# A change to a kernel

A Trainium2 kernel in raw Bass. Each change is traced through the code before it is run; then its result is given, and at the end why.

## The inputs

From the reference program:

~~~python
D_MODEL = 1024
BATCH = 1
SEQ = 512
DEPTH = 1
A_WIDTH = 256
A_GROUPS = 4
A_GDIM = A_WIDTH // A_GROUPS
CHUNK = 128
B_WIDTH = 256
POOL_WINDOWS = (2, 4, 8, 16)
B_GROUPS = len(POOL_WINDOWS)
B_GDIM = B_WIDTH // B_GROUPS
C_HEADS = 4
C_HEAD_DIM = 64
C_VDIM = 2 * C_HEAD_DIM
C_QK_WIDTH = C_HEADS * 2 * C_HEAD_DIM
C_V_WIDTH = C_HEADS * C_VDIM
Q_BLOCK = 128
N_BUCKETS = 32
MAX_EXACT = 16
MAX_DISTANCE = 128
IN_COLS = 2 * A_WIDTH + B_WIDTH + 2 * C_QK_WIDTH + C_V_WIDTH
N_BRANCH = 3
D_FF = 2816
CONV_WIDTH = 3
EPS = 1e-6
MEM_LEN = 256
A_HEADS = 8
A_HEAD_DIM = 64
A_WIDTH_2 = A_HEADS * A_HEAD_DIM
MOBA_BLOCK = 256
MOBA_TOPK = 3
G_HEADS = 4
G_WIDTH = D_MODEL - A_WIDTH_2
G_HEAD_V = G_WIDTH // G_HEADS
G_KEY_WIDTH = G_WIDTH // 2
G_HEAD_K = G_KEY_WIDTH // G_HEADS
G_GATE_RANK = 16
G_GATE_NORM = 16.0
G_CHUNK = 64
MIX_WIDTH = A_WIDTH_2 + G_WIDTH
IN_SPLITS = (A_WIDTH_2, A_WIDTH_2, A_WIDTH_2, G_KEY_WIDTH, G_KEY_WIDTH, G_WIDTH, G_GATE_RANK, G_WIDTH)
X_HEADS = 4
def setup_inputs(seed=0):
    out = dict(first_inputs(seed))
    for name, value in second_inputs(seed + 1).items():
        if name != "x":
            out[name + "_2"] = value
    return out
def setup_inputs(seed=0):
    import zlib
    import numpy as np
    out = dict(_drawn_inputs(seed))
    spreads = {}
    factors = {'b_gate': 8.0,
     'sgu_ln_g': 3.821,
     'sgu_ln_b': 8.0,
     'sgu_b': 2.968,
     'diff_lam': 6.582,
     'conv_b': 8.0,
     'b_gate_2': 2.76,
     'g_norm_2': 3.052,
     'norm_xattn_2': 8.0,
     'norm_mem_2': 7.251,
     'norm_mlp_2': 5.9}
    for name, (base, spread) in spreads.items():
        noise = np.random.default_rng([zlib.crc32(name.encode()), seed]).standard_normal(out[name].shape)
        drawn = base * np.exp(spread * noise) if base else spread * noise
        out[name] = jnp.asarray(drawn.astype(out[name].dtype))
    for name, factor in factors.items():
        out[name] = (out[name] * factor).astype(out[name].dtype)
    return out
~~~

## The kernel

This version passes the check below. Parts that the changes do not touch are left out, as marked.

~~~python
import math
import numpy as np
import concourse.bass as bass
from concourse import mybir
F32 = mybir.dt.float32
F32R = mybir.dt.float32r
U32 = mybir.dt.uint32
ALU = mybir.AluOpType
ACT = mybir.ActivationFunctionType
AX_X = mybir.AxisListType.X
P = 128
D = 1024
KT = D // P
T = 512
# ... lines 15 to 26 left out
LINE = 640
# ... lines 28 to 41 left out
M = 256
# ... lines 43 to 56 left out
CHUNK = 128
# ... lines 58 to 65 left out
    at = 0
# ... lines 67 to 74 left out
class Panel:
    def __init__(self, first, step=0, i=0):
# ... lines 77 to 79 left out
        row = first - UNITS1 if first >= P_END1 else first
# ... lines 81 to 84 left out
class Counted:
    def __init__(self, sem, before):
        self.sem, self.before = sem, before
    def at(self, n):
        return self.before + n
# ... lines 90 to 100 left out
        self.pair = PLAIN1 // 4 * (c == 0) + i
# ... lines 102 to 133 left out
class Up2:
    def __init__(self, u):
        self.index = P_FF2 + u
        self.slot = self.index % RING
        row = P_FF2 - UNITS1 + u
# ... lines 139 to 155 left out
        self.eng, self.sem, self.n, self.per, self.i = eng, sem, 0, 0, 0
# ... lines 157 to 177 left out
def semaphores(nc):
# ... lines 179 to 205 left out
    (s.pv_done, s.o_evac, s.gated, s.o_squared) = named(
        "pv_done o_evac gated o_squared")
    (s.ocol_done, s.omean_ready, s.opow_done) = named(
        "ocol_done omean_ready_rows_scaled opow_done")
# ... lines 210 to 237 left out
    (s.og_evac, s.og_squared, s.gcol_done, s.gmean_ready) = named(
        "og_evac og_squared gcol_done gmean_ready")
# ... lines 240 to 247 left out
    (s.xturned_ready, s.xpv_done, s.ox_hi, s.ox_ready) = named(
        "xturned_ready xpv_done ox_hi ox_ready")
    (s.acted2, s.act2_hi, s.act2_ready, s.final_scaled) = named(
# ... lines 251 to 257 stand in the diff
    s.load = named(" ".join(f"load{n}" for n in range(RING)))
    s.x_in = named(" ".join(f"x_raw_in{n}" for n in range(4)))
    uses = [uses_of1(h) for h in range(2)]
    sums = 2 * sum(GROUPS1) + 4 * CHUNKS1
    s.block_in1 = ([Counted(sem, 32) for sem in s.x_in],
                   [Counted(s.line_in, 32), Counted(s.lines_out, 32), Counted(s.first_in, 16), Counted(s.early_in, 64)])
    s.base_in1 = Counted(s.consts_in, 16), Counted(s.vec_in, 16)
    s.block_copied1, s.xn_ready = Counted(s.m_summed, KT), Counted(s.yab_written, 4)
    s.x_gained, s.xn_hi, s.xn_lo = Counted(s.m_hi, KT), Counted(s.m_hi, 2 * KT), Counted(s.m_ready, KT)
    s.combined1 = Counted(s.va_gelu, 1)
    s.summed1 = Counted(s.v_normed, 1)
    s.taken1 = Counted(s.ln_pow, 1)
    s.seeded1 = Counted(s.lam_exps, 1)
    s.gate_in, s.late_in = Counted(s.vec_in, 16 + 16 * uses[1]), Counted(s.consts_in, 16 + 16 * uses[0])
    s.base_in = Counted(s.consts_in, 32 + 16 * uses[0]), Counted(s.vec_in, 48 + 16 * uses[1])
    s.block_in = ([Counted(sem, 32 + 16 * uses[0]) for sem in s.x_in],
                  [Counted(sem, 16 * len(range(n, P_FF2 - UNITS1 + PLAIN2, RING))) for n, sem in enumerate(s.load)])
    s.added_in1 = named("added_in0 added_in1")
    s.added_in = [Counted(sem, 32 * n) for sem, n in zip(s.added_in1, uses)]
    s.block_copied, s.block_taken = Counted(s.tapped, FT1), Counted(s.conved, FT1)
    s.x_scaled, s.x_combined = Counted(s.gelued, FT1), Counted(s.acted, FT1)
    s.xs_hi, s.xs_ready = Counted(s.act_hi, FT1), Counted(s.act_ready, FT1)
    s.rectified = Counted(s.act_steps, 1)
    s.combined = Counted(s.va_gelu, 1 + FT1 // 2)
    s.summed = Counted(s.v_normed, 1 + sums)
    s.taken = Counted(s.ln_pow, 1 + 6 * CHUNKS1)
    s.seeded = Counted(s.lam_exps, 1 + CHUNKS1)
    s.x_turned = Counted(s.line_done, 1)
# ... lines 286 to 292 stand in the diff
def build(nc, dram, out):
    s = semaphores(nc)
    b = place(nc)
    scratch = nc.dram_tensor("bias_lines", (HEADS, P * LINE), F32).ap()
# ... lines 297 to 313 left out
KB = 1024
def place(nc):
    b = Names()
    base = (nc.sbuf_base + 31) // 32 * 32
    def at(name, offset, shape, dt=F32):
        return nc.alloc_sbuf_tensor_at(name, [P] + shape, dt, offset=base + int(offset))
    off = [112 * KB]
    def nxt(name, shape, dt=F32):
        start = off[0]
        off[0] += (4 * int(np.prod(shape)) + 31) // 32 * 32
        return at(name, start, shape, dt)
    b.x = nxt("x", [KT, T])
    b.hh = nxt("hh", [KT, T], F32R)
    b.hl = nxt("hl", [KT, T], F32R)
    b.stage = nxt("stage", [RING, D])
    b.wh = nxt("wh", [RING, D], F32R)
    b.wl = nxt("wl", [RING, D], F32R)
    b.rrow = nxt("rrow", [T])
    b.sumsq = nxt("sumsq", [T])
    b.tmp = nxt("tmp", [2, T])
    b.diag = nxt("diag", [2, T])
    b.consts = nxt("consts", [2, P])
    b.vec = nxt("vec", [NVEC])
    b.half_bg = nxt("half_bg", [24])
    b.gg = nxt("gg", [8])
    b.small = nxt("small", [96])
    b.mx = nxt("mx", [8])
    b.neg = nxt("neg", [8])
    b.sums = nxt("sums", [8])
# ... lines 343 to 348 stand in the diff
    b.qh = at("qh", R(24), [T], F32R)
    b.ql = at("ql", R(26), [T], F32R)
    b.kh = at("kh", R(28), [T], F32R)
# ... lines 352 to 370 left out
    b.poolw = at("poolw", R(74) + 4 * 4 * (T + 16), [2, 64])
    b.pool = at("pool", R(84), [2, T])
    b.onehot = at("onehot", R(96), [T])
# ... lines 374 to 380 stand in the diff
    b.ycl = at("ycl", R(24), [4, T], F32R)
    b.mh = at("mh", R(56), [8, T], F32R)
    b.ml = at("ml", R(72), [8, T], F32R)
# ... lines 384 to 413 left out
    b.gsq = at("gsq", 128 * KB, [4, T])
    parts = 128 * KB
    b.ke = at("ke", parts, [2, 2 * T])
    b.ee = at("ee", parts + 8 * KB, [2, 2 * T])
# ... lines 418 to 423 stand in the diff
    b.wgu = at("wgu", R(109), [256])
    b.yh2 = at("yh2", R(68), [KT, T], F32R)
    b.yl2 = at("yl2", R(84), [KT, T], F32R)
# ... lines 427 to 459 left out
    b.ps = nc.alloc_psum_tensor("ps", [P, 8, 512], F32)
    b.ident = b.consts[:, 0, :]
    b.ones = b.consts[:, 1, :]
# ... lines 463 to 465 left out
    b.expo = sm[:, 8:24]
    b.omean = sm[:, 24:40]
# ... lines 468 to 474 left out
    b.ln_rs = b.omean[:, 0:4]
    b.ln_var = b.omean[:, 4:8]
# ... lines 477 to 484 left out
    b.gmean = b.small2[:, 32:48]
# ... lines 486 to 531 left out
def f32(ap):
    return ap.bitcast(F32)
# ... lines 534 to 541 left out
    at = VEC[name]
    return b.vec[:, bass.ds(at + k, 1)] if not isinstance(k, int) else b.vec[:, at + k:at + k + 1]
def sync_program(nc, sp, s, b, dram, scratch, out):
# ... lines 545 to 577 left out
    def load_row(row, before):
        sp.wait_ge(s.lo_ready, before + 1)
        sp.dma_start(b.stage[:, row % RING, :], stream[row]).then_inc(s.load[row % RING], 16)
# ... lines 581 to 584 left out
    for row in range(P_UP // RING * RING, P_UP):
# ... lines 586 to 633 left out
    for row in range(start + RING, RING * lap):
        load_row(row, row + UNITS1 - RING)
# ... lines 636 to 639 left out
    for row in range(end // RING * RING, end + RING):
        load_row(row, row + UNITS1 - RING)
# ... lines 642 to 678 left out
    for t, sem, count in ((2, s.final_scaled, 1), (3, s.rows_scaled.sem, s.rows_scaled.at(1)),
                          (0, s.rows_scaled.sem, s.rows_scaled.at(2)), (1, s.final_scaled, 2)):
# ... lines 681 to 683 left out
def scalar_program(nc, act, s, b, dram, scratch, line_dram, out):
    A = nc.scalar.activation
    def AR(*args, **kw):
        act.wait_ge(s.vec_in, 16)
        return A(*args, **kw)
# ... lines 689 to 695 left out
    def x_parts(k, name, evac, sums=None):
# ... lines 697 to 700 left out
        AR(b.hh[:, k, :], b.x[:, k, :], ACT.Copy, scale=col(b, name, k)).then_inc(s.x_hi, 1)
    def x_square(k, half):
        AR(b.tmp[:, half, :], b.x[:, k, :], ACT.Square).then_inc(s.x_squared, 1)
    def row(n):
# ... lines 705 to 711 stand in the diff
    act.wait_ge(s.load[0], 16)
    A(b.wh[:, 0, half:D], b.stage[:, 0, half:D], ACT.Copy).then_inc(s.hi_ready, 1)
    act.wait_ge(s.vec_in, 16)
# ... lines 715 to 724 left out
    for t in range(TT):
        act.wait_ge(s.x_in[t], 32)
        A(b.rows[:, t, :], b.rows[:, t, :], ACT.Square, scale=1.0 / 32,
          accum_out=b.sums[:, t:t + 1]).then_inc(s.x_squared, KT // TT)
    hi(Panel(P_U + RING))
    row(1)
# ... lines 731 to 757 left out
    def gate(g, half, dst, evac):
        act.wait_ge(s.evac, evac + 1)
        bias = b.half_bg[:, g:g + 1] if isinstance(g, int) else b.half_bg[:, bass.ds(g, 1)]
        AR(dst, b.tmp[:, half, :], ACT.Tanh, bias=bias, scale=0.5).then_inc(s.gated, 1)
# ... lines 762 to 766 left out
    with act.Fori(0, 4) as i:
        act.dma_start(b.bias[:], bias_tile(scratch, i)).then_inc(s.bias_in, 16)
        act.wait_ge(s.evac, E_K + 4)
        AR(b.qh[:], b.qk[:, i, :], ACT.Copy, scale=0.125).then_inc(s.qk_hi, 1)
        AR(b.kh[:], b.qk[:, 4 + i, :], ACT.Copy).then_inc(s.qk_hi, 1)
        act.wait_ge(s.evac, E_V + 4)
        AR(b.vh[:], b.v[:, :, bass.ds(P * i, P)], ACT.Copy).then_inc(s.v_hi, 1)
# ... lines 774 to 785 left out
                    act.wait_ge(s.turned, 4 * i + kb + 1)
                    w = (TT - kb) * P
                    A(b.th[:, turned_offset(kb):turned_offset(kb) + w], b.ps[:, 5 + kb % 2, 0:w],
                      ACT.Copy).then_inc(s.turned_hi, 1)
# ... lines 790 to 803 stand in the diff
        if u == 1:
            for k in range(4):
                act.wait_ge(s.yab_written, k + 1)
                A(b.yabh[:, k, :], b.yab[:, k, :], ACT.Copy).then_inc(s.yab_hi, 1)
        if 3 <= u < 7:
            h = u - 3
            act.wait_ge(s.o_normed, h + 1)
            A(b.ych[:, h, :], b.o[:, h, :], ACT.Copy, scale=b.subln).then_inc(s.yc_hi, 1)
    act.wait_ge(s.yab_ready, 4)
    act.wait_ge(s.yc_ready, 4)
    for i in range(2):
        for u in range(4):
            hi(Panel(P_PROJ + u + RING + RING * i))
            act.wait_ge(s.m_summed, 4 * i + u + 1)
            AR(b.mh[:, 4 * i + u, :], b.tmp[:, 0, :], ACT.Copy, scale=0.5).then_inc(s.m_hi, 1)
# ... lines 819 to 864 left out
    def tap1(j, a, waits):
        act.wait_ge(s.evac, waits)
        act.wait_ge(s.acted, j - j % 2)
        AR(b.cb[:, a, :], b.gb[:, a, :], ACT.Identity, bias=col(b, "conv_b", j),
           scale=col(b, "conv2", j)).then_inc(s.tapped, 1)
# ... lines 870 to 893 left out
    def gain_x(k):
        m, j = divmod(k, 2)
        tokens = lambda ap: ap.rearrange("p (h c) -> p h c", h=2)
        AR(b.xn[j][:, 0:2, m, :], tokens(b.x[:, k, :]), ACT.Copy,
           scale=col(b, "ffn_norm_g", k)).then_inc(s.x_gained.sem, 1)
# ... lines 899 to 906 left out
    def x11_parts():
        act.wait_ge(s.panel_done, Up1(PLAIN1 - 1).index + 1)
        act.wait_ge(s.xn_lo.sem, s.xn_lo.at(XN_LO.index("X11T") + 1))
        high, low = xn_parts(b, "X11")
        A(high, f32(b.x11h[:]), ACT.Copy).then_inc(s.xn_hi.sem, 1)
# ... lines 912 to 939 left out
    for c in range(CHUNKS1):
        for i in range(GROUPS1[c]):
# ... lines 942 to 945 left out
            pair = own.pair - 1 if i or c == 0 else None
# ... lines 947 to 989 left out
    def next_hi(k):
        AR(b.hh[:, k, :], b.x[:, k, :], ACT.Copy, scale=b.gg[:, k:k + 1]).then_inc(s.x_hi, 1)
    def next_squares(n, k):
        if n > 4:
            act.wait_ge(s.sums, 18 + n - 2)
        AR(b.sq1[:, n % 4, :] if n else b.sumsq[:], b.x[:, k, :], ACT.Square).then_inc(s.x_squared, 1)
        if n > 4:
            act.wait_ge(s.sums2, n - 2)
        AR(b.sq2[:, n % 4, :] if n else b.sum2[:], b.x[:, k, :], ACT.Square,
           scale=col(b, "final_norm_g", k)).then_inc(s.x_second, 1)
# ... lines 1000 to 1015 left out
def bias_tile(scratch, h):
    row = scratch[h, P - 1:P - 1 + (LINE - 1) * P]
# ... lines 1018 to 1021 left out
def vector_program(nc, dve, s, b):
    V = nc.vector
# ... lines 1024 to 1026 left out
    def lo(p):
        dve.wait_ge(s.hi_ready, p.index + 1)
        wh, wl = parts_of(b, p)
        if isinstance(p.index, int) and p.index == P_GLR:
            rest, stage = gate_rest(wh), gate_rest(b.stage[:, p.stage, :])
            V.tensor_tensor(rest, stage, f32(rest), ALU.subtract).then_inc(s.lo_ready, 1)
# ... lines 1033 to 1037 left out
    def x_rest(k, name, count):
        dve.wait_ge(s.x_hi, count)
        scale = b.gg[:, bass.ds(k, 1)] if name == "gg" else col(b, name, k)
# ... lines 1041 to 1050 left out
    V.memset(b.rrow[:], 0.0).then_inc(s.blank_set, 1)
# ... lines 1052 to 1093 left out
        ins = V.tensor_scalar(b.va[:, t, :], b.ps[:, 2 + t // 2, 256 * (t % 2):256 * (t % 2) + 256],
                              b.rs[:, t:t + 1], None, ALU.mult)
# ... lines 1096 to 1119 left out
    every, high, low = slice(0, P), slice(64, P), slice(0, 64)
# ... lines 1121 to 1124 left out
    for parts, src in ((low, b.s1), (high, b.s2)):
# ... lines 1126 to 1132 left out
    for parts, src in ((low, b.s1), (high, b.s2)):
# ... lines 1134 to 1171 left out
    def score_pair(i, qb, before, biases):
        w = P * (qb + 1)
        for c in range(2):
            n = 4 * c + qb
            dve.wait_ge(s.score_done, 8 * i + 8 * before + 2 * qb + c + 1)
            V.memset(b.turn[:, n:n + 1], 0.0)
            V.tensor_tensor_reduce(b.s[:, c, pairs_offset(qb):pairs_offset(qb + 1)],
                                   b.ps[:, 4 + 2 * (qb % 2) + c, 0:w], biases[c][:, (TT - 1 - qb) * P:T], 1.0, -3.0e38,
                                   ALU.add, ALU.max, b.mx[:, n:n + 1]).then_inc(s.scored, 1)
        dve.wait_ge(s.scored, 8 * i + 8 * before + 2 * qb + 2)
        V.tensor_scalar(b.neg[:, qb::TT], b.mx[:, qb::TT], -1.0, None, ALU.mult).then_inc(s.negated, 1)
    HEAD_STEPS = 1 + 4 + 2
    with dve.Fori(0, 4) as i:
# ... lines 1185 to 1223 left out
                    V.tensor_tensor(b.tl[:, at:at + w], b.ps[:, 5 + kb % 2, 0:w], f32(b.th[:, at:at + w]),
                                    ALU.subtract).then_inc(s.turned_ready, 1)
        dve.wait_ge(s.pv_done, i + 1)
# ... lines 1227 to 1238 stand in the diff
                                ALU.subtract).then_inc(s.yab_ready, 1)
        if 3 <= u < 7:
            h = u - 3
# ... lines 1242 to 1329 left out
    def normalise(name):
        x, tokens = xn_block(b, name), one if name in ("X11T", "X12") else two
# ... lines 1332 to 1405 left out
    def take1(c, n, j, tiles, tokens, bank, op):
# ... lines 1407 to 1409 left out
        V.tensor_tensor(b.x[:, tiles, tokens], b.x[:, tiles, tokens], sums, op).then_inc(s.taken1.sem, 1)
    one, two = slice(M, T), slice(0, M)
# ... lines 1412 to 1457 left out
    for c in range(CHUNKS1):
# ... lines 1459 to 1465 left out
        for i in range(GROUPS1[c]):
# ... lines 1467 to 1470 left out
            pair = own.pair - 1 if i or c == 0 else None
# ... lines 1472 to 1559 left out
def gpsimd_program(nc, pool, s, b, dram):
    G = nc.gpsimd
    G.memset(b.lines[0:HEADS, T:LINE], NEG).then_inc(s.lines_set, 1)
    def power(n):
        pool.wait_ge(s.mean_ready, n)
        G.tensor_tensor(b.rs, b.mean, b.expo[:, 0:4], ALU.pow).then_inc(s.pow_done, 1)
# ... lines 1566 to 1570 left out
    G.tensor_tensor(b.ln_rs, b.ln_var, b.expo[:, 0:4], ALU.pow).then_inc(s.ln_pow, 1)
    pool.wait_ge(s.omean_ready, 1)
    G.tensor_tensor(b.ors, b.omean, b.expo, ALU.pow).then_inc(s.opow_done, 1)
# ... lines 1574 to 1604 left out
    G.tensor_tensor(b.rsa, b.mean, b.expo[:, 0:4], ALU.pow).then_inc(s.pow_a, 1)
    pool.wait_ge(s.mean_b, 1)
    G.tensor_tensor(b.rs, b.mean, b.expo[:, 0:4], ALU.pow).then_inc(s.pow_done, 1)
    pool.wait_ge(s.mmean_ready, 1)
    G.tensor_tensor(b.mrs, b.mmean, b.expo[:, 0:MT], ALU.pow).then_inc(s.mpow_done, 1)
# ... lines 1610 to 1615 left out
    for n in range(2):
        pool.wait_ge(s.gmean_ready, n + 1)
        G.tensor_tensor(b.grs[:, 8 * n:8 * n + 8], b.gmean[:, 8 * n:8 * n + 8], b.expo[:, 0:8],
# ... lines 1619 to 1643 left out
    for n, part in enumerate((slice(2, 4), slice(0, 1), slice(1, 2))):
        pool.wait_ge(s.mean_ready, 6 + n)
        G.tensor_tensor(b.rs[:, part], b.mean[:, part], b.expo[:, part], ALU.pow).then_inc(s.pow_done, 1)
def tensor_program(nc, pe, s, b):
    MM = nc.tensor.matmul
    def three(out, wh, wl, xh, xl, start, stop):
        MM(out, wh, xh, start=start, stop=False, skip_group_check=True)
        MM(out, wh, xl, start=False, stop=False, skip_group_check=True)
        return MM(out, wl, xh, start=False, stop=stop, skip_group_check=True)
    def begin(p, e):
# ... lines 1654 to 1659 left out
    def features(p, e, slot, xh=None, xl=None, tiles=range(KT), last=KT, width=T, ready=None, between=None):
        xh, xl = (b.hh, b.hl) if xh is None else (xh, xl)
        begin(p, e)
        for n, k in enumerate(tiles):
            for step in (between or {}).get(n, ()):
                step()
            if ready:
                ready(k)
# ... lines 1668 to 1673 stand in the diff
            pe.wait_ge(s.row_ready, n - 1)
        for t in range(TT):
            ins = MM(b.ps[:, 7, t:t + 1], b.sumsq[:, P * t:P * t + P], b.ones[:, 0:1], start=True, stop=True)
        ins.then_inc(s.col_done, 2 if n == 2 else 1)
    def spread(out, r, n=TT):
# ... lines 1679 to 1681 left out
    def row(n):
# ... lines 1683 to 1686 left out
        spread(b.ps[:, 7, :], b.rs).then_inc(s.row_done, 1)
    def x_ready(base):
        return lambda k: pe.wait_ge(s.h_ready, base + k + 1)
    def blank(width):
        MM(b.ps[:, 5, 0:width], b.rrow[:, 0:P], b.rrow[:, 0:width], start=True, stop=True)
    pe.wait_ge(s.blank_set, 1)
# ... lines 1693 to 1695 left out
    MM(b.ps[0:HEADS, 4, :], b.tables[0:NB, :], b.onehot[0:NB, :], start=True, stop=True).then_inc(s.line_done, 1)
    pe.wait_ge(s.x_hi, 1)
    blank(M)
    for part in (range(0, 4), range(4, KT)):
        for u in range(2):
# ... lines 1701 to 1703 left out
            else:
                begin(p, None)
            for k in part:
# ... lines 1707 to 1709 left out
                ins = three(b.ps[:, u, :], wh, wl, b.hh[:, k, :], b.hl[:, k, :], k == 0, k == KT - 1)
            if k == KT - 1:
                ins.then_inc(s.panel_done, 1)
    for m in range(2):
# ... lines 1714 to 1716 left out
        begin(p, None)
        for k in range(4 * m, 4 * m + 4):
            if k == 6:
                row(1)
            wh, wl = w(p, 256 * (k - 4 * m), 256)
            for t in range(TT):
                tok = slice(P * t, P * t + P)
                ins = three(b.ps[:, 2 + t // 2, 256 * (t % 2):256 * (t % 2) + 256],
                            b.hh[:, k, tok], b.hl[:, k, tok], wh, wl, k == 0 and t % 2 == 0, k == KT - 1)
        ins.then_inc(s.panel_done, 1)
    for u in range(2):
        features(Panel(P_POOL + u), E_POOL + u, u)
    with pe.Fori(0, 2) as i:
        for u in range(RING):
            features(Panel(P_Q + u, RING, i), E_Q + u + RING * i, (E_Q + u) % 4)
# ... lines 1732 to 1734 left out
    for f in range(2):
        for c in range(TT):
            for g in range(2):
                ins = MM(b.ps[64 * g:64 * g + 64, 4 + f, P * c:P * c + P],
# ... lines 1739 to 1748 left out
    def tokens(first, e0, done, between={}):
        for m in range(4):
            p = Panel(first + m)
            begin(p, None)
            for t in range(TT):
# ... lines 1754 to 1757 left out
                for n in range(2):
                    k = 2 * m + n
                    wh, wl = w(p, 512 * n, 512)
                    tok = slice(P * t, P * t + P)
                    ins = three(b.ps[:, (e0 + t) % 4, :], b.hh[:, k, tok], b.hl[:, k, tok], wh, wl,
# ... lines 1763 to 1766 left out
    tokens(P_V, E_V, s.v_done)
    def score(i, qb):
# ... lines 1769 to 1771 left out
        tok = slice(P * qb, P * qb + P)
        for n, (q, k) in enumerate(((b.qh, b.kh), (b.qh, b.kl), (b.ql, b.kh))):
            for c in range(2):
                part = slice(64 * c, 64 * c + 64)
                ins = MM(b.ps[:, 4 + 2 * (qb % 2) + c, 0:width], q[part, tok], k[part, 0:width], start=n == 0,
# ... lines 1777 to 1779 left out
    def turn(n, kb, c=0):
# ... lines 1781 to 1789 left out
    def values(n, pair, bank):
        pe.wait_ge(s.v_ready, pair + 1)
        for kb in range(TT):
            pe.wait_ge(s.turned_ready, 4 * n + kb + 1)
            at, width = turned_offset(kb), (TT - kb) * P
            ins = three(b.ps[:, bank, kb * P:T], b.vh[:, kb, :], b.vl[:, kb, :], b.th[:, at:at + width],
                        b.tl[:, at:at + width], kb == 0, kb == TT - 1)
        ins.then_inc(s.pv_done, 1)
    with pe.Fori(0, 4) as i:
        def sc(n):
            return lambda: score(i, n)
        def tn(kb):
            return lambda: turn(i, kb)
        between = {1: {4: [sc(2), sc(3)]},
                   3: {3: [tn(0), tn(1)], 5: [tn(2)], 6: [tn(3)]}}
        for u in range(4):
            features(Panel(P_GATE + u, RING, i), E_GATE + u + RING * i, (E_GATE + u) % 4, between=between.get(u))
            if u == 0:
                pe.wait_ge(s.qk_ready, i + 1)
                pe.wait_ge(s.yab_written, 4)
                score(i, 0)
                score(i, 1)
        values(i, i, 4)
    for u in range(8):
        p = Panel(P_GATE + 16 + u)
        def head_row(h):
            pe.wait_ge(s.opow_done, 1)
            spread(b.ps[:, 4 + h, :], b.ors[:, 4 * h:4 * h + 4]).then_inc(s.orow_done, 1)
        features(p, E_GATE + 16 + u, (E_GATE + 16 + u) % 4,
# ... lines 1819 to 1828 stand in the diff
    for i in range(2):
        for u in range(4):
            p = Panel(P_PROJ + u + RING * i)
            begin(p, None)
            n = 0
            for r, (xh, xl, ks) in enumerate(((b.yabh, b.yabl, (0, 1)), (b.yabh, b.yabl, (2, 3)),
# ... lines 1835 to 1841 left out
                for k in ks:
                    wh, wl = w(p, P * n)
                    ins = three(b.ps[:, 4 * (u % 2) + r, :], wh, wl, xh[:, k, :], xl[:, k, :], k == ks[0],
# ... lines 1845 to 1847 left out
    def four_chunks(p0, e0, xh, xl, ready, between):
        for half in range(2):
            for u in range(4):
                p = Panel(p0 + u)
                if half == 0:
                    begin(p, e0 + u)
                if (half, u) in between:
                    between[half, u]()
                for k in range(4 * half, 4 * half + 4):
# ... lines 1857 to 1861 left out
                    ins = three(b.ps[:, (e0 + u) % 4, :], wh, wl, xh[:, k, :], xl[:, k, :], k == 0, k == KT - 1)
                if half:
                    ins.then_inc(s.panel_done, 1)
    def second_chunks(p0, e0, xh, xl):
        for u in range(4, 8):
            features(Panel(p0 + u), e0 + u, (e0 + u) % 4, xh=xh, xl=xl)
    four_chunks(P_WOUT, E_WOUT, b.mh, b.ml, lambda k: pe.wait_ge(s.m_ready, k + 1), {})
    second_chunks(P_WOUT, E_WOUT, b.mh, b.ml)
    def up1(v):
# ... lines 1871 to 1873 left out
        for k in range(KT):
            if v == 0:
                pe.wait_ge(s.h_ready, 8 + k + 1)
            if v == 0 and k == KT - 1:
                column_sums(2, 18)
            if v == 1 and k == 2:
                row(2)
            ins = three(b.ps[:, v % 4, :], b.wh[:, p.slot, P * k:P * k + P], b.wl[:, p.slot, P * k:P * k + P],
                        b.hh[:, k, :], b.hl[:, k, :], k == 0, k == KT - 1)
        ins.then_inc(s.panel_done, 1)
    def block1(c, i, product, opens=False):
# ... lines 1885 to 1894 left out
        high, low = xn_parts(b, name)
        for m in range(PAIRS2):
            for n in range(2):
                at = M * m + P * n
                ins = three(b.ps[:, bank, M * n:M * n + M], b.wh[:, p.slot, at:at + P], b.wl[:, p.slot, at:at + P],
                            high[:, m, :], low[:, m, :], opens and m == 0 and n == 0, m == PAIRS2 - 1)
        ins.then_inc(s.panel_done, 1)
    def unit1(c, j, opens=False):
        p = Unit1(c, j)
        pe.wait_ge(s.lo_ready, p.index + 1)
        for m in p.pairs:
            if j < P6A:
                pe.wait_ge(s.act_ready, FIRST1[c] + 2 * m + 1 + j % 2)
            for n in range(4):
                at = T * (m % 2) + P * n
                ins = three(b.ps[:, PRODUCT_BANK[j] + n // 2, M * (n % 2):M * (n % 2) + M],
# ... lines 1911 to 1916 left out
    for c in range(CHUNKS1):
# ... lines 1918 to 1953 left out
        pe.wait_ge(s.taken1.sem, s.taken1.at(6 * c + 2))
        unit1(c, Q3A)
        unit1(c, Q3B)
# ... lines 1957 to 1963 stand in the diff
    return v, v[:, :, 0:size], v[:, :, size:2 * size]
def block2_scalar(nc, act, s, b, dram, scratch, A, AR, hi, row, x_parts, x_square, residual_loop, exp_pair):
    hi(Panel(P_QA + RING))
# ... lines 1967 to 1972 left out
    row(3)
# ... lines 1974 to 1978 left out
    for t in range(MT):
        A(b.mem_rows[:, t, :], b.mem_rows[:, t, :], ACT.Square, scale=1.0 / 32,
          accum_out=b.sums[:, t:t + 1]).then_inc(s.mem_sq, 1)
    act.wait_ge(s.mem_scaled, 1)
# ... lines 1983 to 1990 left out
    def pair_parts(i):
# ... lines 1992 to 1995 left out
        AR(b.qh[:], b.qk[:, i, :], ACT.Copy, scale=0.125).then_inc(s.qk_hi, 1)
        AR(b.kh[:], b.qk[:, 4 + i, :], ACT.Copy).then_inc(s.qk_hi, 1)
    def pair_body(i, last):
# ... lines 1999 to 2012 left out
        AR(b.vh[:], b.v[:, :, bass.ds(P * i, P)] if last is False else b.v[:, :, P * i:P * i + P],
# ... lines 2014 to 2021 left out
        act.wait_ge(s.silued, i + 1)
        act.wait_ge(s.evac, 4 * i + E_PAIRS + 2)
        AR(b.tmp[:, 0, :], b.rg[:, i, :], ACT.Tanh, scale=0.5).then_inc(s.gated, 1)
# ... lines 2025 to 2043 left out
    A(b.la[:], b.la[:], ACT.Exp, scale=-1.0).then_inc(s.act_steps, 1)
    act.wait_ge(s.act_steps, 1)
    A(b.la[:], b.la[:], ACT.Ln, bias=b.ones[:, 0:1]).then_inc(s.soft_ready, 1)
    hi(Panel(P_VG + RING))
    act.wait_ge(s.o_evac, 12)
# ... lines 2049 to 2052 left out
    A(b.ebl, run[:, CHUNK - 1::CHUNK], ACT.Exp, scale=1.0 / 16).then_inc(s.last_exped, 1)
    hi(Panel(P_VG + 1 + RING))
    act.wait_ge(s.kd_shift, 1)
    A(b.diag[:], b.diag[:], ACT.Exp, scale=1.0 / 16).then_inc(s.kd_exped, 1)
    hi(Panel(P_VG + 2 + RING))
    act.wait_ge(s.rs_ready, 1)
    for t in range(TT):
# ... lines 2060 to 2063 left out
        A(b.vg[:, t, :], b.ps[:, (E_VG + t) % 4, :], ACT.Copy, scale=b.rs[:, t:t + 1]).then_inc(s.evac, 1)
    A(b.qb[:].rearrange("p r t -> p (r t)"), run, ACT.Exp, scale=1.0 / 16).then_inc(s.b_exped, 1)
# ... lines 2066 to 2068 left out
    def memory_values(m):
        hi(Panel(P_XV + m + RING))
        if m % 4 == 3:
            act.wait_ge(s.mpow_done, 1)
            for t in range(MT):
                A(b.vx[:, t, 512 * (m // 4):512 * (m // 4) + 512], b.ps[:, (E_XV + 2 * (m // 4) + t) % 4, :],
                  ACT.Copy, scale=b.mrs[:, t:t + 1]).then_inc(s.evac, 1)
    for n, size in enumerate(LEVELS):
        act.wait_ge(s.shifted, n + 1)
        _, first, second = level_views(b.ee[:, n % 2, :], size)
        A(second, second, ACT.Exp, scale=1.0 / 16).then_inc(s.level_exped, 1)
        A(first, first, ACT.Exp, scale=-1.0 / 16).then_inc(s.level_exped, 1)
        if n:
            memory_values(n - 1)
    for m in (6, 7):
        memory_values(m)
# ... lines 2085 to 2090 stand in the diff
    residual_loop(P_WOUT2, E_WOUT2, "norm_xattn", 3)
    def key_parts(h):
        if h:
            act.wait_ge(s.xscore_done, 4 * h)
# ... lines 2095 to 2101 left out
    def xq(j):
# ... lines 2103 to 2105 left out
        A(b.qxh[:, j % 2, :], b.tmp[:, j % 2, :], ACT.Copy, scale=XSCALE).then_inc(s.xq_hi, 1)
# ... lines 2107 to 2124 left out
    for j in range(8):
# ... lines 2126 to 2135 left out
        if j == 0:
            row(4)
# ... lines 2138 to 2161 left out
    def square(u):
# ... lines 2163 to 2165 left out
        to = b.mix[:, 2 * (u % 2):2 * (u % 2) + 2, :]
        A(to, b.ps[:, (E_FF2 + u) % 4, :].rearrange("p (h c) -> p h c", h=2), ACT.Relu).then_inc(s.evac, 1)
        act.wait_ge(s.evac, E_FF2 + u + 1)
        A(to, to, ACT.Square).then_inc(s.acted2, 1)
# ... lines 2170 to 2184 left out
    def scale_x(k):
        m, j = divmod(k, 2)
        tokens = lambda ap: ap.rearrange("p (h c) -> p h c", h=2)
        AR(b.xn[j][:, 0:2, m, :], tokens(b.x[:, k, :]), ACT.Copy,
           scale=col(b, "norm_mlp", k)).then_inc(s.x_scaled.sem, 1)
# ... lines 2190 to 2212 left out
    def block_square(n, quarter, at):
        A(b.block[:, at, :, :], b.block[:, at, :, :], ACT.Square).then_inc(s.acted2, 1)
# ... lines 2215 to 2307 left out
    def y_square(n, t, part, to):
        at = 2 * (n % 4)
        if n >= 4:
            act.wait_ge(s.y_squared.sem, s.y_squared.at(n - 3))
        A(b.mix[:, at:at + 2, :], b.y[:, t, part].rearrange("p (h c) -> p h c", c=M), ACT.Square, scale=1.0 / 32,
          accum_out=b.sums[:, to:to + 1]).then_inc(s.y_squared.sem, 1)
    def row_scale(t):
        A(b.scaled[:, t, :], b.scaled[:, t, :], ACT.Copy, scale=b.rs[:, t:t + 1]).then_inc(s.rows_scaled.sem, 1)
# ... lines 2316 to 2334 left out
def block2_vector(nc, dve, s, b, st, lo, evac_row, mean, x_rest, x_sum, residual_loop, score_pair):
    V = nc.vector
# ... lines 2337 to 2365 left out
    for u in range(8):
# ... lines 2367 to 2372 left out
        if u == 3:
            dve.wait_ge(s.mem_in, 16)
            g = b.vec[:, VEC["norm_mem"]:VEC["norm_mem"] + KT]
            V.tensor_tensor(b.mem[:], b.mem[:], g.unsqueeze(2).to_broadcast([P, KT, M]),
                            ALU.mult).then_inc(s.mem_scaled, 1)
        if u == 5:
            dve.wait_ge(s.mem_hi, 1)
            dve.wait_ge(s.mem_scaled, 1)
            V.tensor_tensor(b.meml[:], b.mem[:], f32(b.memh[:]), ALU.subtract).then_inc(s.mem_ready, 1)
            dve.wait_ge(s.mpow_done, 1)
    V.tensor_scalar(b.half_gn, col(b, "g_norm", 0), 0.5, None, ALU.mult).then_inc(s.silued, 1)
# ... lines 2384 to 2388 left out
    def pair_body(i, last):
# ... lines 2390 to 2403 left out
        def out(c):
            dve.wait_ge(s.pv_done, 2 * i + 4 + c + 1)
            part = slice(64 * c, 64 * c + 64)
            V.tensor_copy(b.oa[part, i, :], b.ps[part, 7 if c else 4, :]).then_inc(s.o_evac, 1)
# ... lines 2408 to 2444 left out
        V.scalar_tensor_tensor(b.rg[:, i, :], b.tmp[:, 0, :], 1.0, b.rg[:, i, :], ALU.add,
                               ALU.mult).then_inc(s.silued, 1)
# ... lines 2447 to 2492 left out
    def decayed_keys():
        dve.wait_ge(s.kd_exped, 1)
        V.tensor_tensor(kd, kd, k, ALU.mult).then_inc(s.kd_ready, 1)
        dve.wait_ge(s.silued, 5)
# ... lines 2497 to 2573 left out
            take(n)
        if n < len(LEVELS) - 1:
            lo(Panel(P_XV + n - 1 + RING))
    take(len(LEVELS))
# ... lines 2578 to 2588 stand in the diff
            dve.wait_ge(s.grow_done, h + 1)
            dve.wait_ge(s.og_evac, 4)
            V.tensor_tensor(b.og[:, h, :], b.og[:, h, :], b.ps[:, GROW_BANK[h], :], ALU.mult).then_inc(s.og_normed, 1)
# ... lines 2592 to 2612 left out
    def maxima(h):
        for half in range(2):
# ... lines 2615 to 2617 left out
            st.mark(V.tensor_reduce(b.mx[:, 2 * half:2 * half + 2],
                                    b.ps[:, 4 + half, :].rearrange("p (a m) -> p a m", a=2), AX_X, ALU.max))
        st.wait()
        V.tensor_scalar(b.neg[:, 0:4], b.mx[:, 0:4], -1.0, None, ALU.mult).then_inc(s.xneg, 1)
# ... lines 2622 to 2847 left out
    def last_take(t):
# ... lines 2849 to 2851 left out
        weigh(slice(t, t + 1), left).then_inc(s.weighted.sem, 1)
    def row_mean(t):
        dve.wait_ge(s.y_squared.sem, s.y_squared.at(7 + t))
# ... lines 2855 to 2868 left out
    dve.wait_ge(s.y_squared.sem, s.y_squared.at(6))
    V.scalar_tensor_tensor(b.mean[:, early], b.sums[:, early], 1e-6, b.sums[:, 6:8], ALU.add,
                           ALU.add).then_inc(s.mean_ready, 1)
    last_take(0)
    row_scale(2, 5, 3)
    row_mean(0)
# ... lines 2875 to 2881 stand in the diff
        pe.wait_ge(s.pow_a, 1)
        spread(b.ps[:, 6, :], b.rsa).then_inc(s.rowa_done, 1)
    def memory_row():
        pe.wait_ge(s.mpow_done, 1)
        spread(b.ps[:, 5, 0:M], b.mrs, MT).then_inc(s.mrow_done, 1)
    def second_columns():
        pe.wait_ge(s.sums2, 9)
        pe.wait_ge(s.row_ready, 2)
        for t in range(TT):
            MM(b.ps[:, 7, 4 + t:5 + t], b.sum2[:, P * t:P * t + P], b.ones[:, 0:1], start=True, stop=True)
        column_sums(3, 27)
    pe.wait_ge(s.taken1.sem, s.taken1.at(6 * CHUNKS1 - 2))
    for half in (LATER, SOONER):
        for u in range(2):
            p = Panel(P_QA + u)
            if half is LATER:
                begin(p, None)
            for k in half:
# ... lines 2900 to 2902 left out
                ins = three(b.ps[:, (E_QA + u) % 4, :], wh, wl, b.hh[:, k, :], b.hl[:, k, :], k == LATER[0],
# ... lines 2904 to 2906 left out
    for u in range(2, 8):
        if u in (2, 4):
            pe.wait_ge(s.taken1.sem, s.taken1.at(6 * CHUNKS1))
        features(Panel(P_QA + u), E_QA + u if u > 4 else None, 4 if u == 4 else (E_QA + u) % 4,
                 between={3: {3: [second_columns]}, 4: {3: [norm_rows]},
                          7: {4: [memory_row]}}.get(u))
    tokens(P_VA2, E_VA2, s.v_done)
# ... lines 2914 to 2916 left out
    def pair_body(i):
        def sc(n):
            return lambda: score(4 + i, n)
        def tn(c, kb):
            return lambda: turn(4 + 2 * i + c, kb, c)
        def start():
            pe.wait_ge(s.qk_ready, i + 5)
            pe.wait_ge(s.o_evac, 2 * i + 3)
        def first_values():
            values(4 + 2 * i, 4 + i, 4)
        def second_pair():
            pe.wait_ge(s.o_evac, 2 * i + 4)
            score(4 + i, 1)
        def all_scored():
            pe.wait_ge(s.scored, 8 * i + 40)
        def second_values():
            pe.wait_ge(s.o_evac, 2 * i + 4)
# ... lines 2934 to 2938 left out
        for u in range(4):
            moving = {} if u < 2 else {"xh": b.memh, "xl": b.meml, "width": M}
            features(Panel(P_PAIRS + u, RING, i), E_PAIRS + u + RING * i, (E_PAIRS + u) % 4,
# ... lines 2942 to 2945 left out
    def low_rank():
        p = Panel(P_GLR)
        begin(p, E_GLR)
# ... lines 2949 to 2954 left out
    def logits():
# ... lines 2956 to 2958 left out
        pe.wait_ge(s.o_evac, 12)
# ... lines 2960 to 2964 left out
    tokens(P_VG, E_VG, s.v_done, between={(0, 1): logits})
    pe.wait_ge(s.qk_product, 1)
    pe.wait_ge(s.b_ready, 2)
    for h in range(4):
        part = slice(64 * (h % 2), 64 * (h % 2) + 64)
        MM(b.ps[:, 4 + h, :], b.ones[part, :], b.tmp[part, h // 2, :], start=True, stop=True).then_inc(s.level_done, 1)
    def xv(m):
        p = Panel(P_XV + m)
        begin(p, None)
        half = m // 4
        for t in range(MT):
# ... lines 2976 to 2978 left out
            for n in range(2):
                k = 2 * (m % 4) + n
                wh, wl = w(p, 512 * n, 512)
                tok = slice(P * t, P * t + P)
                ins = three(b.ps[:, e % 4, :], b.memh[:, k, tok], b.meml[:, k, tok], wh, wl, k == 0, k == KT - 1)
# ... lines 2984 to 2993 left out
    for r in range(2):
        for c in range(NC - 1):
            for a in range(2):
                head = 2 * r + a
                ins = MM(b.ps[64 * a:64 * a + 64, 4 + r, P * c:P * c + P], b.kdt[:, r, c, 64 * a:64 * a + 64],
                         b.vg[:, c, P * head:P * head + P], start=True, stop=True, skip_group_check=True)
        ins.then_inc(s.updates_done, 1)
    for level in range(1, len(LEVELS) + 1):
# ... lines 3002 to 3006 left out
        if LEVELS[level - 1] == 1:
            for r in range(2):
                for a in range(2):
                    part = slice(64 * a, 64 * a + 64)
                    ins = MM(b.ps[:, 6 + a, M * r:M * r + M], b.ones[part, :], b.ke[part, level % 2, M * r:M * r + M],
# ... lines 3012 to 3015 left out
        for c in range(2 * TT):
            for a in range(2):
                part = slice(64 * a, 64 * a + 64)
                ins = MM(b.ps[:, (6 if level % 2 else 4) + a, 64 * c:64 * c + 64],
# ... lines 3020 to 3025 left out
    def from_states(r):
        for c in range(1, NC):
            tok = slice(CHUNK * c, CHUNK * c + CHUNK)
            for a in range(2):
                part = slice(64 * a, 64 * a + 64)
                MM(b.ps[:, 4 + 2 * r + a, tok], b.states[part, r, c, :], b.qb[part, r, tok], start=c == 1,
                   stop=False, skip_group_check=True)
    def within(h):
        for t in range(TT):
            tok = slice(P * t, P * t + P)
            ins = MM(b.ps[:, 4 + h, tok], b.vg[:, t, P * h:P * h + P], b.a[:, h // 2, t, h % 2, :], start=False,
                     stop=t == TT - 1, skip_group_check=True)
        ins.then_inc(s.og_done, 1)
    def gated_columns(n):
        if n == 0:
            pe.wait_ge(s.og_evac, 1)
# ... lines 3042 to 3051 stand in the diff
        pe.wait_ge(s.og_evac, 4)
        for h in HEAD_PAIRS[n]:
            if GROW_BANK[h] == 5:
                pe.wait_ge(s.gmean_ready, 2)
            spread(b.ps[:, GROW_BANK[h], :], b.grs[:, 4 * h:4 * h + 4]).then_inc(s.grow_done, 1)
    def mix(u, ks, first, last):
        p = Panel(P_WOUT2 + u)
        if first:
            begin(p, E_WOUT2 + u)
        for k in ks:
# ... lines 3062 to 3065 left out
            ins = three(b.ps[:, (E_WOUT2 + u) % 4, :], wh, wl, yh, yl, k == 0, k == KT - 1)
# ... lines 3067 to 3091 left out
    def xscores(h):
# ... lines 3093 to 3096 left out
        for qb in range(TT):
            tok = slice(P * qb, P * qb + P)
            for d in range(2):
                ins = three(b.ps[:, 4 + qb // 2, M * (qb % 2):M * (qb % 2) + M], b.qxh[:, d, tok], b.qxl[:, d, tok],
# ... lines 3101 to 3110 left out
    def xvalues(h):
        pe.wait_ge(s.xturned_ready, 2 * h + 2)
        pe.wait_ge(s.xv_ready, h + 1)
        for d in range(2):
            for mt in range(MT):
                ins = three(b.ps[:, 6 + d, :], b.vxh[:, mt, P * d:P * d + P], b.vxl[:, mt, P * d:P * d + P],
# ... lines 3117 to 3158 left out
    def x_block(product, m):
        high, low, j, h = {P1: (xh, xl, 0, 1), P2: (xh, xl, 1, 1), R4: (xh, xl, 1, 0), Q5: (sh, sl, 0, 0),
                           P7: (sh, sl, 0, 1), P6: (sh, sl, 1, 0), Q3: (sh, sl, 1, 1)}[product]
        return high[:, m, j, h, :], low[:, m, j, h, :]
    def block(c, g, product, opens=False):
# ... lines 3164 to 3168 left out
        for m in range(PAIRS2):
            high, low = x_block(product, m)
# ... lines 3171 to 3175 left out
    def part(p, m, t, first, last):
        j = p.j
        tok = slice(P * t, P * t + P)
# ... lines 3179 to 3354 left out
~~~

## The check

Each version is built for the chip and then run in the instruction-level simulator with its race detector on. The run must end, and the outputs must be finite and agree with the reference within bounds. A version can fail by a data race, a semaphore race, a deadlock, NaN or inf, wrong values, a read of memory that it has not written, or a refusal by the build. The simulator fills memory that was never written with NaN and refuses most reads of bytes that still belong to an earlier tile.

## Change 1, to the kernel above

~~~diff
--- before.py
+++ after.py
@@ -251,7 +251,7 @@
         "acted2 act2_hi act2_ready final_scaled")
     s.first_in, s.first_hi = named("first_in first_hi")
     (s.mem_scaled, s.silued, s.blank_set) = named(
-        "mem_scaled silued blank_set_half_ready_y_squared")
+        "mem_scaled silued blank_set_half_ready_o_rest_og_rest_y_squared")
     s.a_cleared, s.ke_cleared, s.q_scaled, s.qk_product = named("a_cleared ke_cleared q_scaled qk_product")
     (s.xk_hi, s.xk_ready, s.xv_hi, s.xv_ready) = named(
         "xk_hi xk_ready xv_hi xv_ready")
@@ -286,7 +286,8 @@
     s.x_copied = Counted(s.line_copied, 1)
     s.grow_in = Counted(s.early_in, 64 + 16 * uses[1])
     s.half_ready = Counted(s.blank_set, 1)
-    s.y_squared = Counted(s.blank_set, 2)
+    s.o_rest, s.og_rest = Counted(s.blank_set, 2), Counted(s.blank_set, 6)
+    s.y_squared = Counted(s.blank_set, 10)
     s.rows_scaled = Counted(s.omean_ready, 1)
     s.weighted = Counted(s.ws_masked, 1)
     return s
@@ -343,6 +344,7 @@
     b.rec = nxt("rec", [8])
     b.turn = nxt("turn", [8])
     b.small2 = nxt("small2", [64])
+    b.one = nxt("one", [2], F32R)
     R = lambda kb: kb * KB
     b.qk = at("qk", R(0), [8, T])
     b.v = at("v", R(16), [TT, 512])
@@ -374,7 +376,9 @@
     b.tables = at("tables", R(98), [HEADS])
     b.rows = at("rows", R(36), [TT, D])
     b.gatec = at("gatec", R(36), [8, T])
-    b.osq = at("osq", R(52), [2, T])
+    b.osq = at("osq", R(0), [4, T])
+    b.osqh = at("osqh", R(16), [4, T], F32R)
+    b.osql = at("osql", R(24), [4, T], F32R)
     b.yabh = at("yabh", R(0), [4, T], F32R)
     b.yabl = at("yabl", R(8), [4, T], F32R)
     b.ych = at("ych", R(16), [4, T], F32R)
@@ -418,6 +422,8 @@
     b.states = at("states", parts + 16 * KB, [2, NC, P])
     b.qb = at("qb", parts + 24 * KB, [2, T])
     b.kdt = at("kdt", parts + 28 * KB, [2, TT, P])
+    b.gsqh = at("gsqh", parts + 8 * KB, [4, T], F32R)
+    b.gsql = at("gsql", parts + 28 * KB, [4, T], F32R)
     b.og = at("og", R(36), [4, T])
     b.vx = at("vx", R(44), [MT, D])
     b.glr = at("glr", R(52), [T])
@@ -705,7 +711,7 @@
         act.wait_ge(s.row_done, n)
         A((b.rrow1 if n == 2 else b.rrow)[:], b.ps[:, 7, :], ACT.Copy).then_inc(s.row_ready, 1)
     act.wait_ge(s.steps, 1)
-    A(b.mx[:, 0:1], b.expo[:, 0:1], ACT.Copy)
+    AR(b.one[:], b.expo[:, 0:2], ACT.Copy, scale=-2.0)
     half = D // 2
     act.wait_ge(s.first_in, 16)
     A(b.wh[:, 0, 0:half], b.stage[:, 0, 0:half], ACT.Copy).then_inc(s.first_hi, 1)
@@ -790,14 +796,14 @@
         act.wait_ge(s.scored, 8 * i + 8)
         act.wait_ge(s.score_done, 8 * i + 8)
         act.wait_ge(s.pv_done, i + 1)
-    def square_head(h):
-        act.wait_ge(s.o_evac, h + 1)
-        if h >= 2:
-            act.wait_ge(s.ocol_done, h - 1)
-        A(b.osq[:, h % 2, :], b.o[:, h, :], ACT.Square).then_inc(s.o_squared, 1)
     act.wait_ge(s.pv_done, 4)
-    for h in range(4):
-        square_head(h)
+    for pair in range(2):
+        for h in (2 * pair, 2 * pair + 1):
+            act.wait_ge(s.o_evac, h + 1)
+            A(b.osq[:, h, :], b.o[:, h, :], ACT.Square).then_inc(s.o_squared, 1)
+        for h in (2 * pair, 2 * pair + 1):
+            act.wait_ge(s.o_squared, 2 * pair + h + 1)
+            AR(b.osqh[:, h, :], b.osq[:, h, :], ACT.Copy).then_inc(s.o_squared, 1)
     for u in range(8):
         hi(Panel(P_GATE + 16 + u + RING))
         gate(16 + u, u % 2, b.gatec[:, u, :], E_GATE + 16 + u)
@@ -1227,12 +1233,15 @@
         V.tensor_copy(b.o[:, i, :], b.ps[:, 4, :]).then_inc(s.o_evac, 1)
         dve.wait_ge(s.gated, 4 * i + 4)
     st.leave(4)
+    for h in range(4):
+        dve.wait_ge(s.o_squared, 2 * (h // 2) + h + 3)
+        V.tensor_tensor(b.osql[:, h, :], b.osq[:, h, :], f32(b.osqh[:, h, :]), ALU.subtract).then_inc(s.o_rest.sem, 1)
     for u in range(8):
         gate(Panel(P_GATE + 16 + u), 16 + u, u % 2, (E_GATE + 16 + u) % 4)
         lo(Panel(P_GATE + 16 + u + RING))
         if u == 1:
             dve.wait_ge(s.ocol_done, 4)
-            V.tensor_scalar(b.omean, b.ps[:, 7, 0:16], 1.0 / P, 1e-5, ALU.mult, ALU.add).then_inc(s.omean_ready, 1)
+            V.tensor_scalar(b.omean, b.ps[:, 7, 0:32:2], 1.0 / P, 1e-5, ALU.mult, ALU.add).then_inc(s.omean_ready, 1)
             for k in range(4):
                 dve.wait_ge(s.yab_hi, k + 1)
                 V.tensor_tensor(b.yabl[:, k, :], b.yab[:, k, :], f32(b.yabh[:, k, :]),
@@ -1668,6 +1677,10 @@
             wh, wl = w(p, P * n)
             ins = three(b.ps[:, slot, 0:width], wh, wl, xh[:, k, 0:width], xl[:, k, 0:width], k == 0, k == last - 1)
         ins.then_inc(s.panel_done, 1)
+    def token_sums(out, high, rest, t):
+        tok = slice(P * t, P * t + P)
+        MM(out, high[:, tok], b.one[:], start=True, stop=False)
+        return MM(out, rest[:, tok], b.one[:], start=False, stop=True)
     def column_sums(n, sums):
         pe.wait_ge(s.sums, sums)
         if n > 1:
@@ -1819,10 +1832,9 @@
                  between={5: [lambda: head_row(u - 3)]} if 3 <= u < 7 else None)
         if u < 2:
             for h in (2 * u, 2 * u + 1):
-                pe.wait_ge(s.o_squared, h + 1)
+                pe.wait_ge(s.o_rest.sem, s.o_rest.at(h + 1))
                 for t in range(TT):
-                    ins = MM(b.ps[:, 7, 4 * h + t:4 * h + t + 1], b.osq[:, h % 2, P * t:P * t + P],
-                             b.ones[:, 0:1], start=True, stop=True)
+                    ins = token_sums(b.ps[:, 7, 8 * h + 2 * t:8 * h + 2 * t + 2], b.osqh[:, h, :], b.osql[:, h, :], t)
                 ins.then_inc(s.ocol_done, 1)
     pe.wait_ge(s.yab_ready, 4)
     pe.wait_ge(s.yc_ready, 4)
@@ -1957,7 +1969,7 @@
         pe.wait_ge(s.taken1.sem, s.taken1.at(6 * c + 3))
         unit1(c, R4A)
         unit1(c, R4B)
-    block2_tensor(nc, pe, s, b, MM, three, begin, w, features, column_sums, row, spread, x_ready, tokens, score, turn,
+    block2_tensor(nc, pe, s, b, MM, three, begin, w, features, token_sums, column_sums, row, spread, x_ready, tokens, score, turn,
                   values, four_chunks, second_chunks)
 def level_views(ap, size):
     v = ap.rearrange("p (n w) -> p n w", w=2 * size)
@@ -2085,6 +2097,8 @@
     for h in range(4):
         act.wait_ge(s.og_done, h + 1)
         A(b.gsq[:, h, :], b.ps[:, 4 + h, :], ACT.Square).then_inc(s.og_squared, 1)
+        act.wait_ge(s.og_squared, 2 * h + 1)
+        AR(b.gsqh[:, h, :], b.gsq[:, h, :], ACT.Copy).then_inc(s.og_squared, 1)
     for h in range(4):
         act.wait_ge(s.og_normed, h + 1)
         A(b.yh2[:, 4 + h, :], b.og[:, h, :], ACT.Copy, scale=b.half_gn).then_inc(s.y_hi, 1)
@@ -2578,11 +2592,13 @@
     for m in (5, 6, 7):
         lo(Panel(P_XV + m + RING))
     for h in range(4):
-        dve.wait_ge(s.og_squared, h + 1)
+        dve.wait_ge(s.og_squared, 2 * h + 1)
         V.tensor_tensor(b.og[:, h, :], b.ps[:, 4 + h, :], b.rg[:, h, :], ALU.mult).then_inc(s.og_evac, 1)
+        dve.wait_ge(s.og_squared, 2 * h + 2)
+        V.tensor_tensor(b.gsql[:, h, :], b.gsq[:, h, :], f32(b.gsqh[:, h, :]), ALU.subtract).then_inc(s.og_rest.sem, 1)
     for n in range(2):
         dve.wait_ge(s.gcol_done, 2 * n + 2)
-        V.tensor_scalar(b.gmean[:, 8 * n:8 * n + 8], b.ps[:, 4 + n, 8 * n:8 * n + 8], 1.0 / P, 1e-6, ALU.mult,
+        V.tensor_scalar(b.gmean[:, 8 * n:8 * n + 8], b.ps[:, 4 + n, 16 * n:16 * n + 16:2], 1.0 / P, 1e-6, ALU.mult,
                         ALU.add).then_inc(s.gmean_ready, 1)
     for heads in HEAD_PAIRS:
         for h in heads:
@@ -2875,7 +2891,7 @@
     last_take(1)
     row_mean(1)
     row_scale(1, 7, 5)
-def block2_tensor(nc, pe, s, b, MM, three, begin, w, features, column_sums, row, spread, x_ready, tokens, score, turn,
+def block2_tensor(nc, pe, s, b, MM, three, begin, w, features, token_sums, column_sums, row, spread, x_ready, tokens, score, turn,
                   values, four_chunks, second_chunks):
     def norm_rows():
         row(3)
@@ -3042,10 +3058,9 @@
         else:
             pe.wait_ge(s.og_evac, 2)
         for h in HEAD_PAIRS[n]:
-            pe.wait_ge(s.og_squared, h + 1)
+            pe.wait_ge(s.og_rest.sem, s.og_rest.at(h + 1))
             for t in range(TT):
-                ins = MM(b.ps[:, 4 + n, 4 * h + t:4 * h + t + 1], b.gsq[:, h, P * t:P * t + P], b.ones[:, 0:1],
-                         start=True, stop=True)
+                ins = token_sums(b.ps[:, 4 + n, 8 * h + 2 * t:8 * h + 2 * t + 2], b.gsqh[:, h, :], b.gsql[:, h, :], t)
             ins.then_inc(s.gcol_done, 1)
     def gated_rows(n):
         pe.wait_ge(s.gpow_done, n + 1)
~~~

### Trace

1. Hunks in order.
 - `semaphores`: `blank_set` gains `o_rest` at offset 2 and `og_rest` at 6; `y_squared` moves from 2 to 10.
 - `place`: new `one` [2] F32R after `small2`. `osq` moves from R(52) [2,T] to R(0) [4,T]. New `osqh` at R(16), `osql` at R(24), `gsqh` at parts+8 KB, `gsql` at parts+28 KB, each [4,T].
 - ACT start: the dummy write of `mx` becomes a write of `one` from `expo`.
 - ACT block 1: per head a square, then a rounded copy, both on `o_squared`.
 - DVE block 1: four subtractions into `osql`; `omean` reads bank 7, columns 0:32:2.
 - PE: new `token_sums`, used on bank 7 and, in block 2, on banks 4 and 5; passed to `block2_tensor`.
 - ACT block 2: a copy into `gsqh`, second increment on `og_squared`.
 - DVE block 2: `gsql` subtraction; `gmean` reads stride 2.

2. Semaphore counts. `blank_set` takes the memset (1) and `half_ready` (2), then `o_rest` for h=0..3 gives 3, 4, 5, 6, `og_rest` gives 7 to 10, and `y_squared` starts at 11. Four plus four increments match the move of `y_squared` from 2 to 10. PE waits `s.o_rest.at(h + 1)` = 3..6 and `s.og_rest.at(h + 1)` = 7..10. The `half_ready` increment is in left-out lines; the printed counts close.

3. `o_squared`. ACT order is square 0, square 1, copy 0, copy 1, square 2, square 3, copy 2, copy 3, giving 1..8. ACT waits `2 * pair + h + 1`: h=0 gives 1, h=1 gives 2, h=2 gives 5, h=3 gives 6, each the square it reads. DVE waits `2 * (h // 2) + h + 3`: 3, 4, 7, 8, each the copy it reads. All are exact.

4. `one`. `AR(b.one[:], b.expo[:, 0:2], ACT.Copy, scale=-2.0)` gives 1.0 if `expo` is -0.5, which its use as the power of a mean supports; the memset is left out. There is no increment on this write, so does PE see it? PE waits on `o_rest`, which DVE raises after its wait on `o_squared`, and `o_squared` comes from later ACT instructions. The Trainium skill states that ScalarE's queue is strict FIFO, so the later increment stands behind this write. The wait on `vec_in` inside `AR` only moves earlier a wait ACT soon makes; the DMA that satisfies it is in left-out lines.
 Space: the total cannot be formed, since `NVEC` and `sbuf_base` are not printed. Growth is one 32-byte slot.

5. Block 1 overlays. `osq` covers R(0)..R(8), the first half of `qk`; `osqh` covers R(16)..R(24), all of `v`; `osql` covers R(24)..R(32), where `qh`, `ql` and `kh` lie. Is any still read? ACT passes `act.wait_ge(s.pv_done, 4)` first. PE's fourth `values` comes after `qk_ready` and `v_ready` waits and after the score matmuls, so the old contents are finished with. DVE's subtraction follows `o_squared`, hence that same wait.
 Then `yabh` retakes R(0) at u=1. DVE reads `osq` in its four subtractions, then evacuates gate u=0; ACT's `gate` at u=0 waits on `evac` for that evacuation, so the read precedes the overwrite. `ych` and `ycl` retake R(16) and R(24) only after `o_normed`, which follows `omean`, which follows `ocol_done` 4.

6. Bank 7. For h=3, t=3 the columns are 30:32; the first is 0:2. Reading 0:32:2 yields 16 values, as `omean` expects. Each pair is start then accumulate, consecutive on the PE queue, so a start's clearing of the bank's bits hits only finished sums. The moving operand is [P,2] F32R against F32R weights, and the output is fp32 within one bank. DVE reads after `ocol_done` 4; `head_row(3)` writes bank 7 only after `opow_done`.

7. Block 2 counts and banks. ACT increments `og_squared` 1, 2 for head 0 through 7, 8 for head 3. DVE waits 2h+1 before reading the bank and 2h+2 before the subtraction; both exact. For n=1, `gmean` reads 16:32:2, eight values, matching heads 2 and 3 if `HEAD_PAIRS` keeps the old order implied by 8n:8n+8.

8. Block 2 addresses, in KB from the common base. `nxt` starts at 112: `x` [8,512] is 16 KB, 112..128; `hh` 128..144; `hl` 144..160; `stage` begins at 160, each slot D*4 = 4 KB. `parts` is 128. `gsq` is 128..136, over `ke`. `gsqh` is 136..144, over `ee`. `kdt` is [2,TT,P] = 4 KB, 156..160, ending with `hl`. `gsql` is [4,512] fp32 = 8 KB from 156, so 156..164. Heads 0 and 1 lie on `kdt`; heads 2 and 3 lie on 160..164, which is `stage[:, 0, :]`.

9. Is stage slot 0 idle when DVE writes `gsql` heads 2 and 3? Just before that loop DVE runs `for m in (5, 6, 7): lo(Panel(P_XV + m + RING))`, preceded by the `lo` for smaller m. Each `lo` increments `lo_ready`. Sync's `load_row` waits only `s.lo_ready, before + 1` and then issues `sp.dma_start(b.stage[:, row % RING, :], stream[row])`. Over RING consecutive rows every slot occurs once, slot 0 included. So the refill of slot 0, a later `P_WOUT2` row, is released by an earlier `lo` and lands around the time DVE does heads 2 and 3.
 Does DVE wait for that load, or the load for DVE? DVE's waits here are `og_squared` 5..8, raised by ACT squares and copies that follow ACT's `memory_values` loop, whose last printed `hi` is `P_XV + 7 + RING`. The consumer of the refill is `residual_loop(P_WOUT2, ...)`, after these squares in ACT order. Nothing printed joins the DMA's `load` increment to the DVE write, in either direction.

10. Consequence. DVE's writes at 160..164 and the DMA's write of 4 KB to the same bytes are unordered. If DVE is last, a weight row is replaced by residues of squares; if the DMA is last, PE reads weights as the `gsql` rest for heads 2 and 3. PE's `token_sums` read of that range is likewise unordered with the refill. Left-out sync lines could only alter which row it is; the printed `load_row` rule has no further wait.

11. Remaining places. `gsqh` over `ee` is written after `og_done`, which follows the level products. `gsql` heads 0 and 1 over `kdt` follow the matmuls that read it. These hold no second fault on the printed lines.

12. Weighing. Block 1 and the semaphore renumbering close. The fault met is `gsql` spilling 4 KB past `hl` into stage slot 0 while the weight ring is prefetching. The missing order exists on every schedule, so the race detector should report it before values are compared. Wrong values would be the runner-up. The forecast is a data race.

Verdict before the run: it fails with a data race (chance of passing: 5 in 100).

### Result

The version failed with a data race.

~~~text
RaceCondition: Single-core race (core 0)
WRITE(gsql_148) without proper synchronization with prior op WRITE(stage_52) that updates load0 to 464, but this WRITE only waited on load0 >= 448. The prior op is SDMA packets on HWDGE queue of SP (qSPDynamicHW) engines 0,1,2,3,4,5,6,7,8,9,10,11,12,13,14,15 (#202 on engine 0).
Prior Instruction I-459 :  SP DMACopy out=[dt.float32@stage_52_set:[[4096, 128], [1, 1024]], R64[SP_bcreg0_lo:SP_bcreg0_hi]] in=[dt.float32@stream_dram_set:R[SP_tmp_457][[1024, 128], [1, 1024]], R64[SP_bcreg0_lo:SP_bcreg0_hi]] queue=qSPDynamicHW mode=Copy oob_is_err=True cce_op=AluOpType.bypass single_packet=False ant_dge_precooked=True  update:S[load0]+=16
Current Instruction I-5373 : DVE TensorTensor wait:S[og_squared]>=6 out=[dt.float32r@gsql_148_set+1024:[[2048, 128], [1, 512]]] in=[dt.float32@gsq_141_set+1024:[[2048, 128], [1, 512]], dt.float32@gsqh_147_set+1024:[[2048, 128], [1, 512]]] op=AluOpType.subtract  update:S[blank_set_half_ready_o_rest_og_rest_y_squared]++1
~~~

## Trying a fix

Steps 8 and 9 found this: `gsql_148_set+1024` with `og_squared>=6` is head 2, 4 KB in, landing on `stage` slot 0, whose `load0` reaches 464. A repair needs 8 KB ending by 160 KB; heads 2, 3 can take dead `qb`.

~~~diff
--- before.py
+++ after.py
@@ -424,5 +424,5 @@
     b.kdt = at("kdt", parts + 28 * KB, [2, TT, P])
     b.gsqh = at("gsqh", parts + 8 * KB, [4, T], F32R)
-    b.gsql = at("gsql", parts + 28 * KB, [4, T], F32R)
+    b.gsql = at("gsql", parts + 24 * KB, [4, T], F32R)
     b.og = at("og", R(36), [4, T])
     b.vx = at("vx", R(44), [MT, D])
@@ -2596,5 +2596,5 @@
         V.tensor_tensor(b.og[:, h, :], b.ps[:, 4 + h, :], b.rg[:, h, :], ALU.mult).then_inc(s.og_evac, 1)
         dve.wait_ge(s.og_squared, 2 * h + 2)
-        V.tensor_tensor(b.gsql[:, h, :], b.gsq[:, h, :], f32(b.gsqh[:, h, :]), ALU.subtract).then_inc(s.og_rest.sem, 1)
+        V.tensor_tensor(b.gsql[:, (h + 2) % 4, :], b.gsq[:, h, :], f32(b.gsqh[:, h, :]), ALU.subtract).then_inc(s.og_rest.sem, 1)
     for n in range(2):
         dve.wait_ge(s.gcol_done, 2 * n + 2)
@@ -3061,5 +3061,5 @@
             pe.wait_ge(s.og_rest.sem, s.og_rest.at(h + 1))
             for t in range(TT):
-                ins = token_sums(b.ps[:, 4 + n, 8 * h + 2 * t:8 * h + 2 * t + 2], b.gsqh[:, h, :], b.gsql[:, h, :], t)
+                ins = token_sums(b.ps[:, 4 + n, 8 * h + 2 * t:8 * h + 2 * t + 2], b.gsqh[:, h, :], b.gsql[:, (h + 2) % 4, :], t)
             ins.then_inc(s.gcol_done, 1)
     def gated_rows(n):
~~~

`gsql` now covers 152..160 KB. Heads 0 and 1 keep their bytes on `kdt`. Heads 2 and 3 take `qb`, whose last reader, `from_states(1)`, must open banks 6 and 7 before `within(2)` accumulates there, so `og_done` 3 covers it. Writer and reader use the same rotated index, and no count or total changes. The remaining risk is a left-out tile or reader in that range, or a later fault hidden by this one; both look small. Chance of passing: 88 in 100.

The patched version passed the check.

The passing run confirms that moving `gsql` to 152 to 160 KB and rotating its heads cures the race under the check; the patched version was not run on a chip. The rounded split and all waits stay. The try's "needs 8 KB ending by 160 KB" is too narrow: any idle 8 KB clear of the ring would serve. That `from_states(1)` is the last reader of `qb`, and runs before `within(2)`, rested on left-out lines.

## Why change 1 failed

The deciding rule is in the Trainium skill: a DMA has landed only at its full completion count, and engines order themselves only by semaphores. Before the change the squares stood only in `gsq`, at 128 to 136 KB, and `kdt` ended exactly where `stage` begins, so none of these writes reached the ring. A run on the chip, which was not made, could have its weights or rest terms overwritten.

The trace in hindsight. The forecast was right, and by the real cause. Steps 8 and 9 decided it, the first by the addresses and the second by the missing wait, and both hold. Recounted, the counts in steps 2, 3 and 7 hold too: `o_rest` 3 to 6, `og_rest` 7 to 10, `o_squared` waits 3, 4, 7, 8 and `og_squared` waits 5 to 8 for heads 2 and 3. Step 9's "a later `P_WOUT2` row" is a guess, since the row is not printed. Step 2's `half_ready` increment and step 7's `HEAD_PAIRS` rested on left-out lines. The patched version, which differs only in the address of `gsql` and the order of its heads, shows that the rest of the change holds under the check.

To carry over. When a scratch buffer is placed by hand offset over dead buffers, add its size in bytes and compare its end with the next allocation. If it reaches a prefetch ring, look for waits that put its uses after the last read of what that slot held and before the slot's next refill; a wait on the load alone does not keep the loaded row from being overwritten before it is read.
